# A change to a kernel

A Trainium2 kernel in raw Bass. Each change is traced through the code before it is run; then its result is given, and at the end why.

## The inputs

From the reference program:

~~~python
D_MODEL = 1024
BATCH = 1
SEQ = 512
DEPTH = 2
N_MIXERS = 2
N_CONV = (DEPTH + 1) // 2
N_ATTN = DEPTH // 2
CONV_WIDTH = 31
N_HEADS = 16
HEAD_DIM = D_MODEL // N_HEADS
BLOCK_Q = 128
PEER_HEADS = 8
PEER_DQ = 256
PEER_DQH = PEER_DQ // 2
N_KEYS = 128
N_EXPERTS = N_KEYS * N_KEYS
PEER_TOPK = 16
PEER_CHUNK = 128
ADA_CHUNKS = 6
EPS = 1e-6
kernel_name = 'hybrid_conv_stickbreak_peer_adaln'
_drawn_inputs = setup_inputs
def setup_inputs(seed: int = 0) -> dict:
    key = jax.random.key(seed)
    ks = jax.random.split(key, 24)
    D = D_MODEL
    n = jax.random.normal
    f = jnp.float32
    inv = D ** -0.5
    return {
        'x': n(ks[0], (BATCH, SEQ, D), f),
        'c': n(ks[1], (BATCH, D), f),
        'ada_w': n(ks[2], (DEPTH, D, ADA_CHUNKS * D), f) * (0.5 * inv),
        'ada_b': n(ks[3], (DEPTH, ADA_CHUNKS * D), f) * 0.01,
        'norm_mix_g': 1.0 + 0.02 * n(ks[4], (DEPTH, D), f),
        'norm_ffn_g': 1.0 + 0.02 * n(ks[5], (DEPTH, D), f),
        'cv_w_in': n(ks[6], (N_CONV, D, 2 * D), f) * inv,
        'cv_b_in': n(ks[7], (N_CONV, 2 * D), f) * 0.01,
        'cv_w_dw': n(ks[8], (N_CONV, CONV_WIDTH, D), f) * CONV_WIDTH ** -0.5,
        'cv_b_dw': n(ks[9], (N_CONV, D), f) * 0.01,
        'cv_ln_g': 1.0 + 0.02 * n(ks[10], (N_CONV, D), f),
        'cv_ln_b': n(ks[11], (N_CONV, D), f) * 0.01,
        'cv_w_out': n(ks[12], (N_CONV, D, D), f) * inv,
        'cv_b_out': n(ks[13], (N_CONV, D), f) * 0.01,
        'sb_w_qkv': n(ks[14], (N_ATTN, D, 3 * N_HEADS * HEAD_DIM), f) * inv,
        'sb_w_o': n(ks[15], (N_ATTN, N_HEADS * HEAD_DIM, D), f) * (N_HEADS * HEAD_DIM) ** -0.5,
        'pk_w_q': n(ks[16], (DEPTH, D, PEER_HEADS * PEER_DQ), f) * inv,
        'pk_keys': n(ks[17], (DEPTH, PEER_HEADS, 2, N_KEYS, PEER_DQH), f) * PEER_DQH ** -0.5,
        'pk_u': n(ks[18], (DEPTH, N_EXPERTS, D), f) * inv,
        'pk_v': n(ks[19], (DEPTH, N_EXPERTS, D), f),
        'final_g': 1.0 + 0.02 * n(ks[20], (D,), f),
    }
def setup_inputs(seed=0):
    import zlib
    import numpy as np
    out = dict(_drawn_inputs(seed))
    spreads = {}
    factors = {'norm_mix_g': 2.736,
     'cv_b_in': 4.221,
     'cv_b_dw': 3.205,
     'cv_ln_g': 2.922,
     'cv_ln_b': 4.126,
     'cv_b_out': 3.014,
     'final_g': 2.939}
    for name, (base, spread) in spreads.items():
        noise = np.random.default_rng([zlib.crc32(name.encode()), seed]).standard_normal(out[name].shape)
        drawn = base * np.exp(spread * noise) if base else spread * noise
        out[name] = __import__('jax').numpy.asarray(drawn.astype(out[name].dtype))
    for name, factor in factors.items():
        out[name] = (out[name] * factor).astype(out[name].dtype)
    return out
~~~

## The kernel

This version passes the check below. Parts that the changes do not touch are left out, as marked.

~~~python
from contextlib import ExitStack, contextmanager
import concourse.bass as bass
from concourse import mybir
F32 = mybir.dt.float32
I32 = mybir.dt.int32
U32 = mybir.dt.uint32
ALU = mybir.AluOpType
ACT = mybir.ActivationFunctionType
AX = mybir.AxisListType
P = 128
D = 1024
SEQ = 512
DEPTH = 2
KB = D // P
TILES = SEQ // P
HALF = 2 * P
WIDTH = 31
HEADS = 16
HD = D // HEADS
PAIRS = HEADS // 2
PH = 8
NK = 128
# ... lines 23 to 26 left out
NC = 256
CHUNK = KB * NC
# ... lines 29 to 33 left out
ROUND = NK // ROUNDS
GROUPS = ROUND
GROUP = HALF // GROUPS
# ... lines 37 to 40 left out
for _name, _n in (("c", KB), ("g_mix", DEPTH * KB), ("g_ffn", DEPTH * KB), ("b_in", 2 * KB), ("w_dw", KB * WIDTH),
# ... lines 42 to 45 left out
CHAIN = [("ada", 0, 0, 12), ("ada", 0, 1, 12),
         ("glu", 0, 0, 8), ("out", 0, 0, 4), ("pk", 0, 0, 8),
         ("ada", 1, 0, 12),
         ("glu", 0, 1, 8), ("out", 0, 1, 4), ("pk", 0, 1, 8),
         ("ada", 1, 1, 12),
# ... lines 51 to 57 left out
ADA_CHUNKS = 6 * D // NC
ADA_PART = ADA_CHUNKS // 2
SH1, SC1, G1, SH2, SC2, G2 = range(0, ADA_CHUNKS, D // NC)
class Steps:
    def __init__(self, engine, sem, met):
        self.engine, self.sem, self.met, self.count, self.static = engine, sem, met, 0, 0
    def apart(self):
        self.engine.sem_inc(self.met, 1)
    def __call__(self, instruction):
        instruction.then_inc(self.sem, 1)
        self.count = self.count + 1
        self.static += 1
        self.engine.wait_ge(self.sem, self.count)
    def behind(self, instruction):
        instruction.then_inc(self.sem, 1)
        self.engine.wait_ge(self.sem, self.count)
        self.count = self.count + 1
        self.static += 1
    def settle(self):
        self.engine.wait_ge(self.sem, self.count)
# ... lines 78 to 85 left out
def build(nc, a, out):
    with ExitStack() as ctx:
# ... lines 88 to 91 left out
        def sem(name):
            return ctx.enter_context(nc.semaphore(name))
        x = sb("x", [P, TILES, D])
        mod_rows = sb("mod_rows", [P, 3 * D])
        g1_row, sh2_row, sc2_row = (mod_rows[:, i * D:(i + 1) * D] for i in range(3))
        g2_row = sb("g2_row", [P, D])
        u_rows = sb("u_rows", [P, UR, D])
        v_rows = sb("v_rows", [P, VR, D])
        weights = sb("weights", [P, 2, CHUNK])
        h_rows = sb("h_rows", [P, 2, D])
        h_t = sb("h_t", [P, KB, HALF])
        scratch = sb("scratch", [P, 2 * D + 10 * NK])
        region = sb("region", [P, 2 * ROUND * HALF])
# ... lines 105 to 108 left out
        ada_rows = sb("ada_rows", [ADA_CHUNKS, NC])
        ada_bias = sb("ada_bias", [ADA_CHUNKS, NC])
# ... lines 111 to 137 left out
        gate_sum = sb("gate_sum", [P, PH])
        gate_inv = sb("gate_inv", [P, PH])
        xn = scratch[:, 0:D]
        qs = scratch[:, D:2 * D].rearrange("p (s n) -> p s n", s=2)
        rankings = [scratch[:, 2 * D:], mod_rows[:, D:D + 10 * NK]]
        list_ = [r[:, 0:2 * NK].rearrange("p (c n) -> p c n", c=2) for r in rankings]
# ... lines 144 to 149 stand in the diff
        y = mod_rows[:, 0:D]
        pick_t = mod_rows[:, D:D + 3 * HALF].rearrange("p (m t) -> p m t", m=3)
        e_act = mod_rows[:, 2 * D:2 * D + 2 * HALF].rearrange("p (s t) -> p s t", s=2)
        sub_keys = u_rows[:, 0:2 * PH * NK // D, :].rearrange("p r n -> p (r n)")
        keys_t = region[:, 0:4096].rearrange("p (k t) -> p k t", k=KB)
        values = region[:, 4096:8192].rearrange("p (t n) -> p t n", t=TILES)
        q_t = region[:, 8192:10240].rearrange("p (k t) -> p k t", k=KB)
        beta = region[:, 10240:12288].rearrange("p (e t n) -> p e t n", e=2, t=2)
        stay = region[:, 14336:16384].rearrange("p (e t n) -> p e t n", e=2, t=2)
        a_t = region[:, 12288:14336].rearrange("p (e j q) -> p e j q", e=2, q=HALF)
        scores = region[:, 12288:16384].rearrange("p (t n) -> p t n", t=2)
        PAST = WIDTH - 1
        u_t = region[:, 0:KB * (PAST + HALF)].rearrange("p (k t) -> p k t", k=KB)
        c_t = region[:, 2288:4336].rearrange("p (k t) -> p k t", k=KB)
        c_sq = region[:, 4336:6384].rearrange("p (k t) -> p k t", k=KB)
        gate_sig = region[:, 6384:6896].rearrange("p (s t) -> p s t", s=2)
        ln_rstd = region[:, 6896:7152]
# ... lines 167 to 180 stand in the diff
        cols_in, x_in, b_out_in, g_ffn_in, final_in, keys_in = map(
            sem, ("cols_in", "x_in", "b_out_in", "g_ffn_in", "final_in", "keys_in"))
        consts_ready = sem("consts_ready")
        weights_in = [sem(f"weights_in{i}") for i in range(2)]
        bias_in = sem("bias_in")
        acc_full, acc_free = sem("acc_full"), sem("acc_free")
        c_silu_ready, c_pad_ready, ada_full, ada_taken, ada_ready, cols_full, rows_full, mod_ready, rows_ready = map(
            sem, ("c_silu_ready", "c_pad_ready", "ada_full", "ada_taken", "ada_ready", "cols_full", "rows_full", "mod_ready",
                  "rows_ready"))
        root_ready, rstd_ready, xn_ready, xn_t_full, h_t_ready, h_rows_ready = map(
            sem, ("root_ready", "rstd_ready", "xn_ready", "xn_t_full", "h_t_ready", "h_rows_ready"))
        sig_ready, conv_ready, mean_full, centred, squared, var_full, dev_ready, normed, silu_ready = map(
            sem, ("sig_ready", "conv_ready", "mean_full", "centred", "squared", "var_full", "dev_ready", "normed", "silu_ready"))
        scores_full, scores_ready = map(sem, ("scores_full", "scores_ready"))
        best_ready, exp_ready, picks_ready = map(sem, ("best_ready", "exp_ready", "picks_ready"))
        z_full, sigs_ready, a_ready, a_t_full, a_t_ready, o_full, o_ready = map(
            sem, ("z_full", "sigs_ready", "a_ready", "a_t_full", "a_t_ready", "o_full", "o_ready"))
        idx_staged = sem("idx_staged")
        u_in = [sem(f"u_in{i}") for i in range(UR)]
        v_in = [sem(f"v_in{i}") for i in range(VR)]
        u_used, v_used = sem("u_used"), sem("v_used")
        dots_ready, gelu_ready, acts_ready, x_peer = map(sem, ("dots_ready", "gelu_ready", "acts_ready", "x_peer"))
        utab_in = [sem(f"utab_in{i}") for i in range(2)]
        vtab_in = [sem(f"vtab_in{i}") for i in range(2)]
        picks_t_full, picks_t_ready, hots_ready, gates_full, gates_ready = map(
            sem, ("picks_t_full", "picks_t_ready", "hots_ready", "gates_full", "gates_ready"))
        e_dots_full, e_gelu_ready, e_act_ready, vtab_used, e_out_full = map(
            sem, ("e_dots_full", "e_gelu_ready", "e_act_ready", "vtab_used", "e_out_full"))
        act_steps, dve_steps, pool_steps = sem("act_steps"), sem("dve_steps"), sem("pool_steps")
        pool_waits_met, dve_waits_met = sem("pool_waits_met"), sem("dve_waits_met")
        out_ready, stored = sem("out_ready"), sem("stored")
# ... lines 212 to 215 left out
        def half_no(l, h):
            return 2 * l + h
        def norm_no(l, h, which, tt):
            return (half_no(l, h) * 2 + which) * 2 + tt
        N_NORMS = 4 * 2 * DEPTH
        PK = {(l, h): half_no(l, h) * 8 for l in range(DEPTH) for h in range(2)}
# ... lines 222 to 230 stand in the diff
            src = {("ada", l, part): a[f"ada{l}"][part * ADA_PART:(part + 1) * ADA_PART] for l in range(DEPTH) for part in range(2)}
            for h in range(2):
                src |= {("glu", 0, h): a["w_in"], ("out", 0, h): a["w_out"], ("qkv", 1, h): a["w_qkv"],
                        ("out", 1, h): a["w_o"], ("pk", 0, h): a["pk0"], ("pk", 1, h): a["pk1"]}
            def tables(l, before):
                def block_in(i, s, first):
                    n = i + dense_no(l, 0)
                    sp.wait_ge(*((acc_full, before - 1 + s) if first else (e_dots_full, n - 1)))
                    sp.dma_start(weights[:, s, 0:D], a["u_t"][bass.ds(i + l * NK, 1), :, :].rearrange("a p n -> p (a n)")
# ... lines 240 to 242 left out
                    sp.dma_start(weights[:, s, D:2 * D], a["pk_v"][bass.ds((i + l * NK) * NK, NK), :]).then_inc(vtab_in[s], 16)
# ... lines 244 to 248 left out
            for at, (stage, l, h, count) in enumerate(CHAIN):
# ... lines 250 to 257 left out
                for s in range(2):
                    if before is None:
                        load(s, s, None, 0)
                    elif stage == "qkv" and h == 0:
# ... lines 262 to 268 left out
                if stage == "ada" and h == 0:
                    if l:
                        sp.wait_ge(ada_ready, l)
                    sp.dma_start(ada_bias[:, :], a["ada_b"][l, :].rearrange("(i n) -> i n", n=NC)).then_inc(bias_in, 16)
# ... lines 273 to 275 left out
                if (stage, h) == ("ada", 0) and l == 0 or (stage, h) == ("qkv", 0):
                    if l:
                        sp.wait_ge(e_act_ready, l * NK)
                    sp.dma_start(g_ffn_row, a["g_ffn"][l, :].partition_broadcast(P)).then_inc(g_ffn_in, 16)
# ... lines 280 to 282 left out
                if (stage, l, h) in (("ada", 1, 1), ("pk", 1, 1)):
                    tables(0 if stage == "ada" else 1, base + count)
            sp.wait_ge(e_act_ready, DEPTH * NK)
            sp.dma_start(final_row, a["final_g"].partition_broadcast(P)).then_inc(final_in, 16)
            for t in range(TILES):
                sp.wait_ge(out_ready, t + 1)
                sp.dma_start(out[t * P:(t + 1) * P, :], x[:, t, :]).then_inc(stored, 16)
            sp.wait_ge(stored, 16 * TILES)
        @block.gpsimd
        def _(pool):
# ... lines 293 to 304 left out
            steps(nc.gpsimd.memset(ones_mean[:, :], 1.0 / D))
# ... lines 306 to 309 left out
            pool.sem_inc(u_used, U_CREDIT)
            pool.sem_inc(v_used, V_CREDIT)
# ... lines 312 to 336 left out
            for q in range(2 * DEPTH):
# ... lines 338 to 349 left out
        def _(pe):
            pe.sem_inc(acc_free, CREDIT)
            pe.sem_inc(scores_ready, CREDIT)
            pe.sem_inc(gates_ready, CREDIT)
# ... lines 354 to 362 left out
            def by_token(lhs):
                def product(s, i):
                    for tt in range(2):
                        for k in range(KB):
                            last = nc.tensor.matmul(acc[s][:, tt * NC:(tt + 1) * NC], lhs(k, tt),
                                                    weights[:, s, k * NC:(k + 1) * NC], start=k == 0, stop=k == KB - 1)
                    return last
                return product
            def by_channel(s, i):
                for c in range(2):
                    for k in range(KB):
                        last = nc.tensor.matmul(acc[s][:, c * HALF:(c + 1) * HALF],
                                                weights[:, s, k * NC + c * P:k * NC + (c + 1) * P], h_t[:, k, :],
                                                start=k == 0, stop=k == KB - 1)
                return last
            def norm(l, h, which):
                for tt in range(2):
# ... lines 380 to 383 left out
                    for g in range(2):
                        for j in range(4):
                            k = 4 * g + j
                            last = nc.tensor.transpose(mid[g][:, j * P:(j + 1) * P], xn[:, k * P:(k + 1) * P], ident[:, :])
                        last.then_inc(xn_t_full, 1)
            def ada(l, part):
# ... lines 390 to 396 stand in the diff
                    window = ADA_CHUNKS - 1 - n
                    for k in range(KB):
                        last = nc.tensor.matmul(out_e[0][0:ADA_CHUNKS, 0:NC], c_pad[:, k, window:window + ADA_CHUNKS],
                                                weights[:, i % 2, k * NC:(k + 1) * NC], start=n + k == 0,
                                                stop=n == ADA_CHUNKS - 1 and k == KB - 1)
# ... lines 402 to 422 stand in the diff
                pe.wait_ge(h_t_ready, norm_no(0, h, 0, 1) + 1)
                chunks("glu", 0, h, by_channel)
                pe.wait_ge(conv_ready, h + 1)
                for k in range(KB):
                    last = nc.tensor.matmul(mid[0][:, 0:HALF], ones_mean[:, :], c_t[:, k, :], start=k == 0, stop=k == KB - 1)
                last.then_inc(mean_full, 1)
                pe.wait_ge(squared, h + 1)
                for k in range(KB):
                    last = nc.tensor.matmul(mid[1][:, 0:HALF], ones_mean[:, :], c_sq[:, k, :], start=k == 0, stop=k == KB - 1)
                last.then_inc(var_full, 1)
                pe.wait_ge(silu_ready, h + 1)
                chunks("out", 0, h, by_token(lambda k, tt: c_t[:, k, tt * P:(tt + 1) * P]))
            def attention(h):
# ... lines 436 to 439 left out
                        pe.wait_ge(weights_in[s], i * 16 + (base // 2 + 1) * 16)
                        pe.wait_ge(acc_free, i * 2 + (base + s + 1))
                        by_channel(s, i).then_inc(acc_full, 1)
                with pe.Fori(0, 2) as i:
                    for s in range(2):
                        base = BASE["qkv", 1, h] + 8
# ... lines 446 to 451 stand in the diff
                def logits(head, tt):
                    p, e = head // 2, head % 2
                    unit = (h * HEADS + head) * 2 + tt
                    if unit >= 4:
                        pe.wait_ge(sigs_ready, unit - 3)
                    nc.tensor.matmul(zed[e][tt][:, 0:keys_seen(tt)], q_t[e * HD:(e + 1) * HD, p, tt * P:(tt + 1) * P],
# ... lines 458 to 461 left out
                for head in range(HEADS):
# ... lines 463 to 466 left out
                    for tt in range(2):
# ... lines 468 to 471 left out
                        for j in range(keys_seen(tt) // P):
                            last = nc.tensor.transpose(acc[tt][:, j * P:(j + 1) * P], beta[:, e, tt, j * P:(j + 1) * P], ident[:, :])
                        last.then_inc(a_t_full, 1)
# ... lines 475 to 478 left out
                    for j in range(blocks):
                        q0 = 0 if j < blocks - 1 else P
                        last = nc.tensor.matmul(mid[e][:, q0:HALF], values[:, j, p * P:(p + 1) * P], a_t[:, e, j, q0:HALF],
                                                start=j == 0, stop=j == blocks - 1)
                    last.then_inc(o_full, 1)
                pe.wait_ge(o_ready, (h + 1) * HEADS)
                chunks("out", 1, h, by_token(lambda k, tt: q_t[:, k, tt * P:(tt + 1) * P]))
            def select(l, h):
# ... lines 487 to 489 left out
                def score(s, i):
# ... lines 491 to 493 left out
                    for tt in range(2):
                        for c in range(2):
                            at = tt * 2 * NK + c * NK
                            last = nc.tensor.matmul(mid[s][:, at:at + NK], qs[:, s, c * HALF + tt * P:c * HALF + (tt + 1) * P],
                                                    sub_keys[:, bass.ds(i * (2 * NK) + c * NK, NK)], start=True, stop=True)
                    last.then_inc(scores_full, 1)
# ... lines 500 to 507 left out
                    pe.wait_ge(weights_in[0], i * 16 + (base // 2 + 2) * 16)
                    pe.wait_ge(acc_free, i * 2 + (base + 3))
                    by_channel(0, i).then_inc(acc_full, 1)
                    score(1, i * 2 + 1)
                project(3, 1)
                score(0, 6)
# ... lines 514 to 519 stand in the diff
                        at = m * HALF + tt * P
                        last = nc.tensor.transpose(mid[at // 512][:, at % 512:at % 512 + P], src, ident[:, :])
                last.then_inc(picks_t_full, 1)
                pe.wait_ge(picks_t_ready, l + 1)
                pe.wait_ge(ada_taken, 2)
                for c in range(4):
                    nc.tensor.matmul(out_e[c][:, :], zero_row[0:1, :], zero_row[0:1, 0:1].to_broadcast([1, 512]), start=True, stop=False)
                def gates_group(i, s):
# ... lines 528 to 530 left out
                    for t in range(GROUP):
                        last = nc.tensor.matmul(mid[s][:, t * ROUND:(t + 1) * ROUND], hot2[:, s, t, :], hot1[:, s, t, :],
                                                start=True, stop=True)
                    last.then_inc(gates_full, 1)
                def u_block(pair, s):
# ... lines 536 to 539 left out
                    for k in range(KB):
                        last = nc.tensor.matmul(acc[s][:, 0:HALF], weights[:, s, k * P:(k + 1) * P], h_t[:, k, :],
                                                start=k == 0, stop=k == KB - 1)
                    last.then_inc(e_dots_full, 1)
                def v_block(pair, s):
                    pe.wait_ge(vtab_in[s], pair * 16 + (dense_no(l, 0) // 2 + 1) * 16)
                    pe.wait_ge(e_act_ready, pair * 2 + (dense_no(l, 0) + s + 1))
                    for tt in range(2):
                        for c in range(2):
                            last = nc.tensor.matmul(out_e[2 * tt + c][:, :], e_act[:, s, tt * P:(tt + 1) * P],
                                                    weights[:, s, D + c * 512:D + (c + 1) * 512], start=False, stop=False)
                    last.then_inc(vtab_used, 1)
# ... lines 552 to 564 left out
                u_block(NK // 2 - 1, 1)
                v_block(NK // 2 - 1, 0)
                v_block(NK // 2 - 1, 1)
                for c in range(4):
                    last = nc.tensor.matmul(out_e[c][:, :], zero_row[0:1, :], zero_row[0:1, 0:1].to_broadcast([1, 512]), start=False, stop=True)
                last.then_inc(e_out_full, 1)
# ... lines 571 to 580 stand in the diff
                    select(*at)
                elif what == "peer":
                    peer(at[0])
        @block.scalar
        def _(act):
            steps = Steps(act, act_steps, None)
            act.wait_ge(consts_ready, 1)
            act.wait_ge(cols_in, 16)
            nc.scalar.activation(c_act[:, :], col("c"), ACT.Silu).then_inc(c_silu_ready, 1)
            def roots(n, t, xn_free):
# ... lines 591 to 594 left out
                nc.scalar.activation(root[:, :], sumsq[:, :], ACT.Sqrt, scale=1.0 / D, bias=eps_col[:, :]).then_inc(root_ready, 1)
                act.wait_ge(rstd_ready, n + 1)
            def scaled(t):
                nc.scalar.activation(xn[:, :], x[:, t, :], ACT.Copy, scale=rstd[:, t % 2:t % 2 + 1]).then_inc(xn_ready, 1)
            def norm(l, h, which):
                if which:
                    act.wait_ge(acc_free, acc_done("out", l, h))
# ... lines 602 to 608 stand in the diff
                    rows_made = 2 * l + (tt * which if h == 0 else 2)
                    if tt == 0:
                        roots(n // 2, 2 * h, (h_rows_ready, rows_made) if rows_made else None)
                    elif rows_made:
                        act.wait_ge(h_rows_ready, rows_made)
                    scaled(2 * h + tt)
                    for g in range(2):
                        act.wait_ge(xn_t_full, 2 * n + g + 1)
                        for j in range(4):
                            k = 4 * g + j
                            last = nc.scalar.activation(h_t[:, k, tt * P:(tt + 1) * P], mid[g][:, j * P:(j + 1) * P], ACT.Identity,
                                                        scale=mod_cols[:, 2 * which + 1, k:k + 1],
                                                        bias=mod_cols[:, 2 * which, k:k + 1])
                    last.then_inc(h_t_ready, 1)
            def conv(h):
                base = BASE["glu", 0, h]
                with act.Fori(0, 4) as i:
                    for s in range(2):
                        act.wait_ge(acc_full, i * 2 + (base + s + 1))
                        nc.scalar.activation(gate_sig[:, s, :], acc[s][:, HALF:2 * HALF], ACT.Sigmoid,
# ... lines 629 to 632 left out
                nc.scalar.activation(ln_rstd, mid[1][:, 0:HALF], ACT.Sqrt, bias=eps_col[:, :]).then_inc(dev_ready, 1)
                act.wait_ge(normed, h + 1)
                for k in range(KB):
                    last = nc.scalar.activation(c_t[:, k, :], c_t[:, k, :], ACT.Silu, scale=col("ln_g", k), bias=col("ln_b", k))
                last.then_inc(silu_ready, 1)
            def attention(h):
                base = BASE["qkv", 1, h]
                for kind in range(3):
                    with act.Fori(0, 2) as i:
                        for s in range(2):
                            act.wait_ge(acc_full, i * 2 + (base + 4 * kind + s + 1))
                            two = acc[s][:, :].rearrange("p (c t) -> p c t", c=2)
                            if kind == 0:
                                to = q_t[:, bass.ds(i * 4 + 2 * s, 2), :]
                            elif kind == 1:
                                to = keys_t[:, bass.ds(i * 4 + 2 * s, 2), h * HALF:(h + 1) * HALF]
                            else:
                                to = values[:, 2 * h:2 * h + 2, bass.ds(i * (2 * NC) + s * NC, NC)]
                            nc.scalar.activation(to, two, ACT.Copy).then_inc(acc_free, 1)
                if h:
                    exps(1, 0)
                act.wait_ge(picks_ready, TILES + 2 * h)
                def sigmoids(head, e):
                    for tt in range(2):
                        n = (2 * h + tt + 1) * P
                        act.wait_ge(z_full, (head + h * HEADS) * 2 + (tt + 1))
                        for to, sign in ((stay, -1), (beta, 1)):
                            last = nc.scalar.activation(to[:, e, tt, 0:n], zed[e][tt][:, 0:n], ACT.Sigmoid, scale=sign * HD ** -0.5)
                        last.then_inc(sigs_ready, 1)
                def head_out(head, p, e, more):
                    if more:
                        sigmoids(head + 1, 1 - e)
                    for tt in range(2):
                        n = (2 * h + tt + 1) * P
                        act.wait_ge(a_t_full, (head + h * HEADS) * 2 + (tt + 1))
                        nc.scalar.activation(a_t[:, e, 0:n // P, tt * P:(tt + 1) * P],
                                             acc[tt][:, 0:n].rearrange("p (j q) -> p j q", q=P), ACT.Copy).then_inc(a_t_ready, 1)
                    act.wait_ge(o_full, head + (h * HEADS + 1))
                    nc.scalar.activation(q_t[e * HD:(e + 1) * HD, bass.ds(p, 1), :],
                                         mid[e][e * HD:(e + 1) * HD, 0:HALF].unsqueeze(1), ACT.Copy).then_inc(o_ready, 1)
# ... lines 673 to 678 left out
            def select(l, h):
# ... lines 680 to 682 left out
                def take_q(i, s):
                    act.wait_ge(acc_full, i + (base + 1))
                    nc.scalar.activation(qs[:, s, :], acc[s][:, :], ACT.Copy).then_inc(acc_free, 1)
                def take_scores(i, s):
                    act.wait_ge(scores_full, i + (PK[l, h] + 1))
                    nc.scalar.activation(scores[:, :, bass.ds(i * (2 * NK), 2 * NK)],
                                         mid[s][:, :].rearrange("p (t n) -> p t n", t=2), ACT.Copy).then_inc(scores_ready, 1)
# ... lines 690 to 707 left out
            def peer(l):
                act.wait_ge(picks_t_full, l + 1)
                nc.scalar.activation(pick_t[:, 0:2, :].rearrange("p m t -> p (m t)"), mid[0][:, :], ACT.Copy)
                nc.scalar.activation(pick_t[:, 2, :], mid[1][:, 0:HALF], ACT.Copy).then_inc(picks_t_ready, 1)
                def take_gates(g, i, s):
                    act.wait_ge(gates_full, i * 2 + ((l * ROUNDS + g) * GROUPS + s + 1))
                    nc.scalar.activation(gates_t[:, g % 2, :, bass.ds(i * (2 * GROUP) + s * GROUP, GROUP)],
                                         mid[s][:, 0:GROUP * ROUND].rearrange("p (t i) -> p i t", t=GROUP), ACT.Copy
# ... lines 716 to 720 left out
                for g in range(ROUNDS):
# ... lines 722 to 724 left out
                    def blocks(b):
                        for n in range(PER_BATCH):
                            act.wait_ge(e_dots_full, b * PER_BATCH + (dense_no(l, g) + n + 1))
                            nc.scalar.activation(e_act[:, n % 2, :], acc[n % 2][:, 0:HALF], ACT.Gelu).then_inc(e_gelu_ready, 1)
# ... lines 729 to 733 left out
                            row_gelu(q, b + 1)
                    else:
                        with act.Fori(0, BATCHES // 2 - 1) as b:
                            blocks(b)
                            row_gelu(q, b + (first + 1))
                        blocks(BATCHES // 2 - 1)
# ... lines 740 to 747 stand in the diff
                        act.wait_ge(out_ready, t)
                    scaled(t)
            def ada(l):
                act.wait_ge(acc_full, BASE["ada", l, 1] + ADA_PART)
                nc.scalar.activation(ada_rows[:, :], out_e[0][0:ADA_CHUNKS, 0:NC], ACT.Copy).then_inc(ada_taken, 1)
            for what, *at in ORDER:
                if what == "ada" and at[1]:
                    ada(at[0])
                elif what == "mix":
# ... lines 757 to 760 left out
                elif what == "sel":
# ... lines 762 to 765 left out
                elif what == "peer":
                    peer(at[0])
                elif what == "final":
                    final()
        @block.vector
        def _(dve):
            steps = Steps(dve, dve_steps, dve_waits_met)
            tt_op, ts_op = nc.vector.tensor_tensor, nc.vector.tensor_scalar
            stt_op = nc.vector.scalar_tensor_tensor
# ... lines 775 to 778 left out
                nc.vector.reciprocal(rstd[:, :], root[:, :]).then_inc(rstd_ready, 1)
            def ada(l):
                if l == 0:
                    dve.wait_ge(c_silu_ready, 1)
                    steps(nc.vector.memset(c_pad[:, :, :], 0.0))
                    nc.vector.tensor_copy(c_pad[:, :, ADA_CHUNKS - 1:ADA_CHUNKS], c_act[:, :].unsqueeze(2)).then_inc(c_pad_ready, 1)
# ... lines 785 to 791 stand in the diff
                    for r in range(2):
                        steps(nc.vector.tensor_copy(mod_cols[:, to + r, :].rearrange("p (k c) -> p k c", c=2), columns[:, m + r]))
                at = l * KB
                steps(stt_op(out=mod_cols[:, 1, :], in0=mod_cols[:, 1, :], scalar=1.0, in1=col("g_mix", at, KB),
# ... lines 796 to 805 stand in the diff
                    steps(tt_op(b_out_row, b_out_row, g1_row, ALU.mult))
                dve.wait_ge(g_ffn_in, 16 * (l + 1))
                steps(stt_op(out=sc2_row, in0=sc2_row, scalar=1.0, in1=g_ffn_row, op0=ALU.add, op1=ALU.mult))
            def norm(l, h, which):
                reciprocal_root(norm_no(l, h, which, 0) // 2)
                if which and h == 0:
                    for tt in range(2):
                        n = norm_no(l, h, which, tt)
                        dve.wait_ge(xn_ready, n + 1)
                        steps(tt_op(h_rows[:, tt, :], xn[:, :], sc2_row, ALU.mult))
                        tt_op(h_rows[:, tt, :], h_rows[:, tt, :], sh2_row, ALU.add).then_inc(h_rows_ready, 1)
            def residual(l, h):
                base = BASE["out", l, h]
                with steps.loop(2, 2) as i:
                    for s in range(2):
                        dve.wait_ge(acc_full, i * 2 + (base + s + 1))
                        at = bass.ds(i * (2 * NC) + s * NC, NC)
                        both = y_tmp[:, :].rearrange("p (t n) -> p t n", t=2)
                        steps(tt_op(both, acc[s][:, :].rearrange("p (t n) -> p t n", t=2),
                                    g1_row[:, at].unsqueeze(1).to_broadcast([P, 2, NC]), ALU.mult))
                        to = x[:, 2 * h:2 * h + 2, at]
                        tt_op(to, to, both, ALU.add).then_inc(acc_free, 1)
                        dve.wait_ge(acc_free, i * 2 + (base + CREDIT + s + 1))
            def conv(h):
# ... lines 830 to 835 left out
                for tt in range(2):
                    steps(tt_op(x[:, 2 * h + tt, :], x[:, 2 * h + tt, :], b_out_row, ALU.add))
                base = BASE["glu", 0, h]
                with steps.loop(4, 2 * WIDTH) as i:
                    for s in range(2):
# ... lines 841 to 843 left out
                        stt_op(out=region[:, bass.ds(row, HALF)], in0=acc[s][:, 0:HALF], scalar=col("b_in", i * 2 + s),
                               in1=gate_sig[:, s, :], op0=ALU.add, op1=ALU.mult).then_inc(acc_free, 1)
                    dve.wait_ge(acc_free, i * 2 + (base + CREDIT + 2))
                    for j in range(WIDTH):
                        for s in range(2):
                            row = i * (2 * (PAST + HALF)) + s * (PAST + HALF)
                            to = region[:, bass.ds(i * (2 * HALF) + (2288 + s * HALF), HALF)]
                            seen = region[:, bass.ds(row + j, HALF)]
                            tap = col("w_dw", i * (2 * WIDTH) + (s * WIDTH + j))
                            if j == 0:
                                steps.behind(ts_op(to, seen, tap, col("b_dw", i * 2 + s), ALU.mult, ALU.add))
                            else:
                                steps.behind(stt_op(out=to, in0=seen, scalar=tap, in1=to, op0=ALU.mult, op1=ALU.add))
                steps.settle()
                dve.sem_inc(conv_ready, 1)
                dve.wait_ge(mean_full, h + 1)
                wide = [P, KB, HALF]
                tt_op(c_t, c_t, mid[0][:, 0:HALF].unsqueeze(1).to_broadcast(wide), ALU.subtract).then_inc(centred, 1)
                dve.wait_ge(dev_ready, h + 1)
                steps(nc.vector.reciprocal(ln_rstd, ln_rstd))
                tt_op(c_t, c_t, ln_rstd.unsqueeze(1).to_broadcast(wide), ALU.mult).then_inc(normed, 1)
                residual(0, h)
            def attention(h):
                def head_weights(head, e):
                    keys = [(2 * h + tt + 1) * P for tt in range(2)]
                    for tt, n in enumerate(keys):
                        dve.wait_ge(sigs_ready, head * 2 + (h * HEADS * 2 + tt + 1))
                        own = slice(n - P, n)
                        steps.behind(tt_op(stay[:, e, tt, own], stay[:, e, tt, own], not_past[:, :], ALU.max))
                        steps.behind(tt_op(beta[:, e, tt, own], beta[:, e, tt, own], keep_past[:, :], ALU.mult))
                    for tt, n in enumerate(keys):
                        steps.behind(nc.vector.tensor_tensor_scan(
                            out=stay[:, e, tt, 0:n][:, ::-1], data0=stay[:, e, tt, 0:n][:, ::-1], data1=stay[:, e, tt, 0:n][:, ::-1],
                            initial=1.0, op0=ALU.mult, op1=ALU.bypass))
                    for tt, n in enumerate(keys):
                        if tt:
                            steps.settle()
                        tt_op(beta[:, e, tt, 0:n - 1], beta[:, e, tt, 0:n - 1], stay[:, e, tt, 1:n], ALU.mult).then_inc(a_ready, 1)
# ... lines 882 to 885 left out
            def select(l, h):
# ... lines 887 to 889 left out
                def rank(head):
                    def both(step, *at):
                        for tt in range(2):
                            steps.behind(step(tt, *at))
                    def both_apart(step, *at):
                        for tt in range(2):
                            steps.apart()
                            steps.behind(step(tt, *at))
# ... lines 898 to 909 left out
                    both(lambda tt: tt_op(cand[tt][:, :].rearrange("p (i k) -> p i k", i=TOPK),
                                          top[:, tt, 0, :].unsqueeze(2).to_broadcast([P, TOPK, TOPK]),
                                          top[:, tt, 1, :].unsqueeze(1).to_broadcast([P, TOPK, TOPK]), ALU.add))
# ... lines 913 to 922 left out
                    both(lambda tt: tt_op(onehot[tt], place_f[:, tt, :, :].unsqueeze(3).to_broadcast(sixteens),
                                          iota16[:, :].unsqueeze(1).unsqueeze(1).to_broadcast(sixteens), ALU.is_equal))
                    both(lambda tt: tt_op(onehot[tt], onehot[tt], top_f[:, tt, :, :].unsqueeze(2).to_broadcast(sixteens),
                                          ALU.mult))
                    both(lambda tt: nc.vector.tensor_reduce(best_of[:, tt, :, :], onehot[tt], axis=AX.X, op=ALU.add))
                    here = bass.ds(head * TOPK, TOPK)
                    if h == 0:
                        both(lambda tt: ts_op(pre_idx[:, tt, :], best_of[:, tt, 0, :], float(NK), float(l * NK * NK),
                                              ALU.mult, ALU.add))
                        both(lambda tt: tt_op(pick_idx[:, tt, here], pre_idx[:, tt, :], best_of[:, tt, 1, :], ALU.add))
# ... lines 933 to 940 left out
                steps.settle()
                for tt in range(2):
                    j = 2 * half_no(l, h) + tt
                    gates = pick_gate[:, h, tt, :].rearrange("p (h k) -> p h k", h=PH)
                    tt_op(gates, best_all[:, tt, :, :], best_all[:, tt, :, 0:1].to_broadcast([P, PH, TOPK]), ALU.subtract
                          ).then_inc(best_ready, 1)
                    dve.wait_ge(exp_ready, j + 1)
                    steps(nc.vector.tensor_reduce(gate_sum[:, :], gates, axis=AX.X, op=ALU.add))
                    steps(nc.vector.reciprocal(gate_inv[:, :], gate_sum[:, :]))
                    tt_op(gates, gates, gate_inv[:, :].unsqueeze(2).to_broadcast([P, PH, TOPK]), ALU.mult
                          ).then_inc(picks_ready, 1)
            def u_dot(q, b, r):
                dve.wait_ge(u_in[r], (b + q * BATCHES) * 16 + 16)
                stt_op(out=u_rows[:, r, :], in0=u_rows[:, r, :], scalar=1.0, in1=h_rows[:, q % 2, :], op0=ALU.mult, op1=ALU.mult,
                       accum_out=dots[:, bass.ds(b * BATCH + r, 1)]).then_inc(u_used, 1)
            def dots_done(q, b):
                dve.wait_ge(u_used, (b + q * BATCHES) * BATCH + (BATCH + U_CREDIT))
                dve.sem_inc(dots_ready, 1)
            def weigh(q, b):
                dve.wait_ge(gelu_ready, b + (q * BATCHES + 1))
                at = bass.ds(b * BATCH, BATCH)
                tt_op(acts[:, at], acts[:, at], pick_gate[:, 0, q % 2, at], ALU.mult).then_inc(acts_ready, 1)
                dve.wait_ge(acts_ready, b + (q * BATCHES + 1))
            def v_add(q, b, r):
# ... lines 965 to 967 left out
                stt_op(out=y[:, :], in0=v_rows[:, r % VR, :], scalar=acts[:, bass.ds(b * BATCH + r, 1)], in1=y[:, :],
                       op0=ALU.mult, op1=ALU.add).then_inc(v_used, 1)
            def add_peer(source, t, c):
                half = slice(c * 512, (c + 1) * 512)
                steps(tt_op(y_tmp[:, :], source, g2_row[:, half], ALU.mult))
                steps(tt_op(x[:, t, half], x[:, t, half], y_tmp[:, :], ALU.add))
            def peer(l):
                dve.wait_ge(picks_t_ready, l + 1)
                def hots(g, i, s):
                    dve.wait_ge(gates_ready, i * 2 + ((l * ROUNDS + g) * GROUPS + s + 1))
                    for t in range(GROUP):
                        token = i * (2 * GROUP) + (s * GROUP + t)
                        ts_op(hot2[:, s, t, :], iota_keys[:, :], pick_t[:, 1, bass.ds(token, 1)],
                              pick_t[:, 2, bass.ds(token, 1)], ALU.is_equal, ALU.mult)
                    wide = [P, GROUP, ROUND]
                    steps(tt_op(hot1[:, s, :, :], iota_keys[:, g * ROUND:(g + 1) * ROUND].unsqueeze(1).to_broadcast(wide),
                                pick_t[:, 0, bass.ds(i * (2 * GROUP) + s * GROUP, GROUP)].unsqueeze(2).to_broadcast(wide),
                                ALU.is_equal))
                    dve.sem_inc(hots_ready, 1)
# ... lines 987 to 993 left out
                for g in range(ROUNDS):
# ... lines 995 to 998 left out
                    def four(b, after):
                        weigh(q, b + first)
                        for n in range(PER_BATCH):
                            dve.wait_ge(e_gelu_ready, b * PER_BATCH + (dense_no(l, g) + n + 1))
                            tt_op(e_act[:, n % 2, :], e_act[:, n % 2, :],
                                  region[:, bass.ds(b * (PER_BATCH * HALF) + (g % 2 * ROUND + n) * HALF, HALF)], ALU.mult
# ... lines 1005 to 1016 left out
                            four(b, (q, b + 1))
                    else:
                        with steps.loop(BATCHES // 2 - 1, per) as b:
                            four(b, (q, b + (first + 1)))
                        four(BATCHES // 2 - 1, (q + 1, 0) if q % 2 == 0 else None)
# ... lines 1022 to 1032 stand in the diff
                    if t % 2 == 0:
                        reciprocal_root((N_NORMS + t) // 2)
                    dve.wait_ge(xn_ready, N_NORMS + t + 1)
                    tt_op(x[:, t, :], xn[:, :], final_row, ALU.mult).then_inc(out_ready, 1)
# ... lines 1037 to 1047 stand in the diff
                    select(*at)
                elif what == "peer":
                    peer(at[0])
                elif what == "final":
                    final()
def kernel(**inputs):
# ... lines 1054 to 1057 left out
    def chunked(w):
        n = w.shape[1]
        return np.ascontiguousarray(w.reshape(KB, P, n // NC, NC).transpose(2, 1, 0, 3)).reshape(n // NC, P, CHUNK)
    def column(v):
        return v.reshape(-1, P).T
    w_in = a["cv_w_in"][0].reshape(D, 2, KB, P).transpose(0, 2, 1, 3).reshape(D, 2 * D)
    arrays = {
# ... lines 1065 to 1067 left out
        "pk_u": a["pk_u"].reshape(DEPTH * NK * NK, D), "pk_v": a["pk_v"].reshape(DEPTH * NK * NK, D),
# ... lines 1069 to 1073 left out
    arrays["u_t"] = a["pk_u"].reshape(DEPTH * NK, NK, KB, P).transpose(0, 3, 2, 1).reshape(DEPTH * NK, P, D)
    for l in range(DEPTH):
        arrays[f"ada{l}"] = chunked(a["ada_w"][l])
# ... lines 1077 to 1084 left out
    out = nc.dram_tensor("out", (SEQ, D), F32, kind="ExternalOutput").ap()
    build(nc, aps, out)
    got = run_bass_kernel_spmd(nc, [feeds], core_ids=[0])
    return got.results[0]["out"].reshape(1, SEQ, D)
~~~

## The check

Each version is built for the chip and then run in the instruction-level simulator with its race detector on. The run must end, and the outputs must be finite and agree with the reference within bounds. A version can fail by a data race, a semaphore race, a deadlock, NaN or inf, wrong values, a read of memory that it has not written, or a refusal by the build. The simulator fills memory that was never written with NaN and refuses most reads of bytes that still belong to an earlier tile. The race detector takes semaphore waits and drains, with what follows from them, as order. Queue order serves between TensorE's matmuls and transposes, except in the row-tile case below; on another engine it does not order a compute instruction's write after an earlier compute instruction's read, whatever the distance. It also counts as data races, when nothing orders them, two engines on one PSUM bank and 32-partition quadrant, reads included; two matmuls from different row tiles of one tiling mode into one bank and quadrant; and two Pool instructions in which different Q7 cores both read or both write the same 16 partitions, the cores being counted from each operand's start partition. A wait on an engine's compute instruction covers its earlier compute instructions. Most reads of SBUF or PSUM bytes last written under another tensor's name are refused, padding included.

## Change 1, to the kernel above

~~~diff
--- before.py
+++ after.py
@@ -144,6 +144,7 @@
         rest = [r[:, 2 * NK:4 * NK] for r in rankings]
         cand = [r[:, 4 * NK:6 * NK] for r in rankings]
         onehot = [r[:, 6 * NK:10 * NK].rearrange("p (c i k) -> p c i k", c=2, i=TOPK) for r in rankings]
+        y_tmps = scratch[:, 2 * D:3 * D].rearrange("p (c n) -> p c n", c=2)
         y_tmp = scratch[:, 2 * D + 512:3 * D]
         hot2 = scratch[:, 0:2 * GROUP * NK].rearrange("p (s t n) -> p s t n", s=2, t=GROUP)
         hot1 = scratch[:, 2 * GROUP * NK:2 * GROUP * (NK + ROUND)].rearrange("p (s t n) -> p s t n", s=2, t=GROUP)
@@ -167,14 +168,13 @@
         b_out_row = region[:, 7168:8192]
         sh1_row = region[:, 0:1024]
         sc1_row = region[:, 1024:2048]
-        g_ffn_row = region[:, 2048:3072]
+        g_ffn_row = region[:, 15360:16384]
         final_row = region[:, 0:1024]
         gates_t = region[:, :].rearrange("p (g i t) -> p g i t", g=2, t=HALF)
         out_e = [ps(f"out_e{i}") for i in range(4)]
         acc = [ps("acc0"), ps("acc1")]
         mid = [ps("mid0"), ps("mid1")]
         zed = [out_e[0:2], out_e[2:4]]
-        wide = out_e + acc + mid
         def col(name, i=None, n=1):
             at, size = COLS[name]
             return cols[:, at:at + size] if i is None else cols[:, bass.ds(i + at, n)]
@@ -222,9 +222,9 @@
         block = ctx.enter_context(nc.Block())
         def dense_no(l, g, i=0):
             return (l * ROUNDS + g) * ROUND + i
-        ORDER = [("ada", 0, 0), ("ada", 0, 1), ("spread", 0), ("mix", 0, 0), ("sel", 0, 0), ("ada", 1, 0), ("mix", 0, 1),
+        ORDER = [("ada", 0, 0), ("ada", 0, 1), ("mix", 0, 0), ("sel", 0, 0), ("ada", 1, 0), ("mix", 0, 1),
                  ("sel", 0, 1), ("ada", 1, 1), ("peer", 0),
-                 ("spread", 1), ("mix", 1, 0), ("sel", 1, 0), ("mix", 1, 1), ("sel", 1, 1), ("peer", 1), ("final",)]
+                 ("mix", 1, 0), ("sel", 1, 0), ("mix", 1, 1), ("sel", 1, 1), ("peer", 1), ("final",)]
         @block.sync
         def _(sp):
             sp.dma_start(cols[:, :], a["cols"]).then_inc(cols_in, 16)
@@ -390,7 +390,7 @@
                 pe.wait_ge(c_pad_ready, 1)
                 base = BASE["ada", l, part]
                 if l and part == 0:
-                    pe.wait_ge(ada_taken, l)
+                    pe.wait_ge(rows_ready, 8 * l)
                 for i in range(ADA_PART):
                     n = part * ADA_PART + i
                     pe.wait_ge(weights_in[i % 2], (base + i) // 2 * 16 + 16)
@@ -402,21 +402,22 @@
                     last.then_inc(acc_full, 1)
                 pe.wait_ge(acc_free, base + CREDIT)
                 pe.sem_inc(acc_free, ADA_PART)
-            def spread(l):
+            def spread_columns(l):
                 pe.wait_ge(ada_ready, l + 1)
-                if l:
-                    pe.wait_ge(x_peer, 4 * l)
                 for c in range(2):
                     last = nc.tensor.matmul(mid[0][:, c * ADA_CHUNKS:(c + 1) * ADA_CHUNKS], ada_rows[:, c * P:(c + 1) * P],
                                             ident[0:ADA_CHUNKS, 0:ADA_CHUNKS], start=True, stop=True)
                 last.then_inc(cols_full, 1)
+            def spread_rows(l):
+                if l:
+                    pe.wait_ge(x_peer, 4 * l)
                 for m, first in enumerate((G1, SH2, SC2, G2)):
                     for c in range(D // NC):
-                        to = wide[2 * m + c // 2][:, c % 2 * NC:(c % 2 + 1) * NC]
+                        if m >= 2 and c % 2 == 0:
+                            pe.wait_ge(rows_ready, 8 * l + 2 * (m - 2) + c // 2 + 1)
                         pick = ident[0:ADA_CHUNKS, first + c:first + c + 1].to_broadcast([ADA_CHUNKS, P])
-                        if m == 3 and c == 0:
-                            pe.wait_ge(mod_ready, l + 1)
-                        last = nc.tensor.matmul(to, pick, ada_rows[:, :], start=True, stop=True)
+                        last = nc.tensor.matmul(out_e[2 * (m % 2) + c // 2][:, c % 2 * NC:(c % 2 + 1) * NC], pick, ada_rows[:, :],
+                                                start=True, stop=True)
                         if c % 2:
                             last.then_inc(rows_full, 1)
             def conv(h):
@@ -446,6 +447,7 @@
                         pe.wait_ge(weights_in[s], i * 16 + (base // 2 + 1) * 16)
                         pe.wait_ge(acc_free, i * 2 + (base + s + 1))
                         by_token(lambda k, tt: h_t[:, k, tt * P:(tt + 1) * P])(s, i).then_inc(acc_full, 1)
+                pe.wait_ge(rows_ready, 8 * DEPTH)
                 pe.wait_ge(acc_free, acc_done("qkv", 1, h))
                 def keys_seen(tt):
                     return (2 * h + tt + 1) * P
@@ -514,6 +516,7 @@
                 score(1, 7)
             def peer(l):
                 pe.wait_ge(picks_ready, 4 * (l + 1))
+                pe.wait_ge(mod_ready, 2)
                 for m in range(3):
                     for tt in range(2):
                         src = pick_key[:, tt, m, :] if m < 2 else pick_gate[:, 1, tt, :]
@@ -571,10 +574,12 @@
             for what, *at in ORDER:
                 if what == "ada":
                     ada(*at)
-                elif what == "spread":
-                    spread(at[0])
+                    if at[1]:
+                        spread_columns(at[0])
                 elif what == "mix":
                     norm(at[0], at[1], 0)
+                    if at[1] == 0:
+                        spread_rows(at[0])
                     conv(at[1]) if at[0] == 0 else attention(at[1])
                 elif what == "sel":
                     norm(at[0], at[1], 1)
@@ -602,7 +607,7 @@
                 elif l == 0:
                     act.wait_ge(x_in, 16)
                 else:
-                    act.wait_ge(x_peer, 4)
+                    act.wait_ge(x_peer, 2 + 2 * h)
                 act.wait_ge(mod_ready, l + 1)
                 for tt in range(2):
                     n = norm_no(l, h, which, tt)
@@ -740,8 +745,8 @@
                         if q % 2 == 0:
                             row_gelu(q + 1, 0)
             def final():
-                act.wait_ge(x_peer, 2 * TILES)
                 for t in range(TILES):
+                    act.wait_ge(x_peer, 2 * TILES - (2 if t < 2 else 0))
                     if t % 2 == 0:
                         roots((N_NORMS + t) // 2, t, (out_ready, t) if t else None)
                     else:
@@ -785,7 +790,7 @@
                 dve.wait_ge(ada_taken, l + 1)
                 dve.wait_ge(bias_in, 16 * (l + 1))
                 tt_op(ada_rows[:, :], ada_rows[:, :], ada_bias[:, :], ALU.add).then_inc(ada_ready, 1)
-            def spread(l):
+            def spread_columns(l):
                 dve.wait_ge(cols_full, l + 1)
                 columns = mid[0][:, 0:2 * ADA_CHUNKS].rearrange("p (c m k) -> p m k c", c=2, m=6)
                 for to, m in ((0, 0), (2, 3)):
@@ -796,10 +801,11 @@
                              op0=ALU.add, op1=ALU.mult))
                 stt_op(out=mod_cols[:, 3, :], in0=mod_cols[:, 3, :], scalar=1.0, in1=col("g_ffn", at, KB),
                        op0=ALU.add, op1=ALU.mult).then_inc(mod_ready, 1)
+            def spread_rows(l):
                 rows = [g1_row, sh2_row, sc2_row, g2_row]
                 for i in range(8):
                     dve.wait_ge(rows_full, 8 * l + i + 1)
-                    nc.vector.tensor_copy(rows[i // 2][:, i % 2 * 512:(i % 2 + 1) * 512], wide[i][:, :]).then_inc(rows_ready, 1)
+                    nc.vector.tensor_copy(rows[i // 2][:, i % 2 * 512:(i % 2 + 1) * 512], out_e[i % 4][:, :]).then_inc(rows_ready, 1)
                 dve.wait_ge(rows_ready, 8 * (l + 1))
                 if l == 0:
                     dve.wait_ge(b_out_in, 16)
@@ -1022,11 +1028,16 @@
                         dve.wait_ge(v_used, (q + 1) * PICKS + V_CREDIT)
                         for c in range(2):
                             add_peer(y[:, c * 512:(c + 1) * 512], q % 2, c)
+                dve.sem_inc(x_peer, 2)
                 dve.wait_ge(e_out_full, l + 1)
                 for tt in range(2):
                     for c in range(2):
-                        add_peer(out_e[2 * tt + c][:, :], 2 + tt, c)
-                dve.sem_inc(x_peer, 4)
+                        steps.behind(tt_op(y_tmps[:, c, :], out_e[2 * tt + c][:, :], g2_row[:, c * 512:(c + 1) * 512], ALU.mult))
+                    for c in range(2):
+                        half = slice(c * 512, (c + 1) * 512)
+                        steps.behind(tt_op(x[:, 2 + tt, half], x[:, 2 + tt, half], y_tmps[:, c, :], ALU.add))
+                steps.settle()
+                dve.sem_inc(x_peer, 2)
             def final():
                 dve.wait_ge(final_in, 16)
                 for t in range(TILES):
@@ -1037,11 +1048,11 @@
             for what, *at in ORDER:
                 if what == "ada" and at[1]:
                     ada(at[0])
-                elif what == "spread":
-                    spread(at[0])
+                    spread_columns(at[0])
                 elif what == "mix":
                     if at[1] == 0:
                         norm(at[0], 0, 0)
+                        spread_rows(at[0])
                     conv(at[1]) if at[0] == 0 else attention(at[1])
                 elif what == "sel":
                     norm(at[0], at[1], 1)
~~~

### Trace

1. Hunks in order.
- `y_tmps`: two 512-column temporaries at scratch 2048:3072. Its upper half is `y_tmp`.
- `g_ffn_row`: moves from region 2048:3072 to 15360:16384. `wide` is dropped.
- ORDER: loses its "spread" entries.
- PE `ada`: waits `rows_ready` 8*l instead of `ada_taken`.
- `spread` splits into `spread_columns` (mid[0]) and `spread_rows` (only out_e[0..3], each used twice, gated by `rows_ready`).
- PE attention: waits `rows_ready` 16 before the logits. PE `peer` waits `mod_ready` 2.
- PE dispatch: columns after ada part 1, rows after the first norm of a layer.
- ACT: norm waits `x_peer` 2+2h, `final` waits 6 or 8.
- DVE: same split, `x_peer` goes 2 + 2 per layer, add_peer of tiles 2 and 3 is pipelined with `steps.behind`. Dispatch: rows after `norm(l,0,0)`.

2. Sizes. `region` is 2*ROUND*HALF, and the views reach 16384, so ROUND is 32, ROUNDS 4, GROUP 8. scratch holds 2048+1280 = 3328 columns, so `y_tmps` ends at 3072, inside. hot1 occupies scratch 2048:2560, under `y_tmps[:, 0]`. PE's reads of hot1 precede `last.then_inc(e_out_full, 1)`, which DVE awaits before the first write there.

3. The `behind` pipeline. Each call issues instruction k, then waits until k-1 is complete. Sequence: M0, M1, A0, A1, M0', M1', A0', A1'. A0 is issued after M0 is done, A1 after M1, M0' after A0 (the reader of y_tmps 0), M1' after A1. `steps.settle()` closes A1' before `dve.sem_inc(x_peer, 2)`. The distance of two is exactly enough.

4. out_e rotation, l=0. PE writes m=0 to out_e[0], [1]; m=1 to out_e[2], [3]. m=2 c=0 waits `rows_ready` 1, c=2 waits 2; m=3 waits 3, then 4. DVE copy i reads `out_e[i % 4]` after rows_full i+1, and its completion is rows_ready i+1. So out_e[0] is rewritten only after copy 0. For l=1 the values are 9 to 12, also consistent. Before that, PE awaits `x_peer` 4, after DVE's last read of out_e. No bank conflict. out_e[0] in ada(1,0) is protected by rows_ready 8; ada_rows is refilled by ACT only after part 1's acc_full, which follows PE's row products.

5. mod_cols and mid[0]. `spread_columns(1)` now runs before `peer(0)` and overwrites mod_cols. The last layer-0 reader is ACT's norm in sel(0,1), which precedes ACT's `ada(1)`; its ada_taken leads to DVE, then ada_ready, cols_full and the overwrite. Layer-1 norms await mod_ready 2. mid[0] is read by DVE before mod_ready 2, and PE's peer awaits that before its transposes into mid. For l=0, xn_ready comes after ACT's `act.wait_ge(mod_ready, l + 1)`. Ordered.

6. x_peer. Layer 0 gives 2 (tiles 0, 1) then 4; layer 1 gives 6 then 8. norm(1,0,0) needs 2, norm(1,1,0) needs 4; final needs 6 for t<2, 8 after. ACT's xn lies over hot2, whose PE reads lie behind gates_full, already consumed by ACT. h_t was last read by u_block, behind e_dots_full, consumed too. No gap.

7. Does moving the rows after the norm lose an order? Earlier, DVE ran all of `spread` before `reciprocal_root`, whose `rstd_ready` ACT awaits. So every DVE access of `spread`, the g_ffn_row read included, preceded ACT's layer. Now rstd_ready is incremented first and `spread_rows` follows it, so that path is gone. The remaining readers of these bytes have to be followed.

8. g_ffn_row at l=0. Region 15360:16384 is next written as `scores` (12288:16384) by ACT in sel(0,0). DVE reads g_ffn_row in `stt_op(out=sc2_row, ...)` before conv(0), and `conv_ready` then `normed` reach PE and ACT before the select. conv's own views end at 7152 and b_out_row lies at 7168:8192. Ordered.

9. g_ffn_row at l=1. SP loads it after `e_act_ready` 128, when DVE's gates_t reads are complete, so the load itself starts safely. DVE in spread_rows(1): eight copies, each with rows_ready +1, to 16; wait rows_ready 16; `dve.wait_ge(g_ffn_in, 32)`; then the stt reading g_ffn_row. That stt comes after the sixteenth increment.

Next user of the bytes: `stay = region[:, 14336:16384]` viewed e=2, t=2, n=512. e=1 begins at 14336+1024 = 15360. For h=0, `sigmoids(1, 1)` writes `stay[:, 1, 0, 0:128]`, columns 15360:15488, and `stay[:, 1, 1, 0:256]`, columns 15872:16128. Both are inside g_ffn_row.

10. What orders those ACT writes after the read? ACT's waits: the qkv acc_full values come from PE; `act.wait_ge(picks_ready, TILES + 2 * h)` is 4 at h=0, which layer 0 already gave; then `z_full` 3 and 4 from PE's logits for head 1. PE's waits: h_t, weights, acc_free (given by ACT), and `pe.wait_ge(rows_ready, 8 * DEPTH)` = 16. Units 2 and 3 are below 4, so no sigs_ready wait. rows_ready 16 covers the copies and DVE's earlier instructions, not the later stt, and not the g_ffn DMA, whose completion only DVE awaits. `steps(stt_op...)` increments dve_steps, which only DVE is seen to await.

11. Could a_ready of head 0 supply the order? It follows the stt on DVE. But ACT's `head_out(0)` calls `sigmoids(head + 1, 1 - e)` before its own `a_t_full` wait, so ACT gets no order there. Only PE placing logits(1) behind its a_ready wait could. Lines 463 to 466, where the next head's logits would be issued, are left out; the position before the tt loop and the `unit - 3` lookahead both fit issuing logits(1) ahead of that wait. No printed line places a_ready before z_full 3.

12. Remaining places. sc2_row, sh2_row and g2_row are consumed by DVE itself. Layer-1 rows overwrite y, pick_t and e_act after x_peer 4 and rows_full; e_act's PE reads are behind e_out_full. No cyclic wait appears: PE's norm comes before its rows, as DVE's reciprocal does, and ACT's scaled xn needs only rstd_ready.

13. Weighing. The rotation, mod_cols move and peer pipeline hold. The fault expected is in layer 1, head 1: ACT's Sigmoid writes into stay e=1 have no order against DVE's read of g_ffn_row. In time the read probably comes long before, so values would be right, but a detector that counts semaphore waits and drains, not time, as order should report a data race. The residual doubt is the unseen position of logits(1).

Verdict before the run: it fails with a data race (chance of passing: 17 in 100).

### Result

The version failed with a data race.

~~~text
RaceCondition: Single-core race (core 0)
WRITE(region) without proper synchronization with prior op READ(region) which is DVE instruction #3290, but this WRITE is only synchronized with DVE instructions through #3289.
Prior Instruction I-13101 : DVE TensorScalarPtr wait:S[g_ffn_in]>=32 out=[dt.float32@mod_rows_set+2048:[[3072, 128], [1, 1024]]] in=[dt.float32@mod_rows_set+2048:[[3072, 128], [1, 1024]], 1, dt.float32@region_set+15360:[[16384, 128], [1, 1024]]] op0=AluOpType.add reverse0=False op1=AluOpType.mult reverse1=False apply_transpose=False is_tensor_scalar_addr=False is_scalar_tensor_tensor=True is_tensor_tensor_scan=False negate_second_output=False  update:S[dve_steps]++1
Current Instruction I-6200 : ACT Activation wait:S[z_full]>=R[Activation_tmp_6197] out=[dt.float32@region_set+15360:[[16384, 128], [1, 128]]] in=[dt.float32@out_e2_set:[[512, 128], [1, 128]], 0, -0.125, 0] func=ActivationFunctionType.Sigmoid 
~~~

## Trying a fix

Steps 9 to 11 found it. READ #3290 (I-13101, `region` 15360, `g_ffn_in` 32) is DVE's `stt_op(out=sc2_row, ...)`; WRITE I-6200 is ACT's Sigmoid into `stay` after `z_full`. Order reached only #3289. A signal after that read must stand before PE's logits, whose `z_full` carries it to ACT.

~~~diff
--- before.py
+++ after.py
@@ -210,4 +210,5 @@
         pool_waits_met, dve_waits_met = sem("pool_waits_met"), sem("dve_waits_met")
         out_ready, stored = sem("out_ready"), sem("stored")
+        ffn_row_used = sem("ffn_row_used")
         CREDIT = 2
         U_CREDIT, V_CREDIT = BATCH, BATCH
@@ -448,5 +449,5 @@
                         pe.wait_ge(acc_free, i * 2 + (base + s + 1))
                         by_token(lambda k, tt: h_t[:, k, tt * P:(tt + 1) * P])(s, i).then_inc(acc_full, 1)
-                pe.wait_ge(rows_ready, 8 * DEPTH)
+                pe.wait_ge(ffn_row_used, DEPTH)
                 pe.wait_ge(acc_free, acc_done("qkv", 1, h))
                 def keys_seen(tt):
@@ -813,4 +814,5 @@
                 dve.wait_ge(g_ffn_in, 16 * (l + 1))
                 steps(stt_op(out=sc2_row, in0=sc2_row, scalar=1.0, in1=g_ffn_row, op0=ALU.add, op1=ALU.mult))
+                dve.sem_inc(ffn_row_used, 1)
             def norm(l, h, which):
                 reciprocal_root(norm_no(l, h, which, 0) // 2)
~~~

`steps` waits for the read to finish before `ffn_row_used` rises, once per layer, so value 2 covers the read, its DMA and all sixteen row copies. PE, then `z_full`, pass this to ACT. No cycle is visible: the row products and qkv chunks precede the wait, and SP loads `g_ffn_row` on `e_act_ready` alone. The remaining risks are one more semaphore and a second race hidden behind the first, perhaps in left-out lines; both look smaller than the evidence for the cure. Chance of passing: 87 in 100.

The patched version passed the check.

The run confirms that `ffn_row_used` closes the reported race and that no hidden one shows; the patched version was not run on a chip. It cures the fault. It gives up the overlap of head 0's logits with the gain load and this read. "On `e_act_ready` alone" is too strong: SP reaches that load after the first two "qkv" loads, whose waits are left out. That the signal "must stand before PE's logits" is too strong as well: a wait of ACT's own for `ffn_row_used`, for instance beside `act.wait_ge(picks_ready, TILES + 2 * h)`, would order the Sigmoid writes after the read without holding the logits, if `rows_ready` 16 stayed in PE's wait for the sake of `out_e`. That form was not run.

## Why change 1 failed

The rule is the check's: semaphore waits and drains give the order, and a wait on an engine's compute instruction covers its earlier compute instructions, not later ones. Before the change, DVE ran all of `spread` ahead of `reciprocal_root`, so ACT's wait for `rstd_ready` put its later Sigmoid writes of the layer behind the read.

On a chip nothing printed orders the pair either; the Trainium skill's page "Trainium Architecture — The Big Picture" calls unsynchronised access to the same memory a real hazard. Whether the write would ever overtake the read was not run.

The trace in hindsight. The trace's forecast was right. Steps 7, 9 and 10 decided it: the lost path through `rstd_ready`, the overlap at column 15360, and `rows_ready` 16 covering only what precedes the read.

The result settles the doubt of step 11, which rested on left-out lines: since the recorded order ends one instruction short of the read, no `a_ready` wait stood before this write. The patched version's pass shows that one signal after the read, awaited ahead of the logits, was the missing order.

To carry over. When a buffer is moved under another engine's later output and its reader is moved past an old handshake, check that the semaphore the writer depends on is incremented by that last reader or once it has completed, not by an instruction ahead of it.
